# A change to a kernel

A Trainium2 kernel in raw Bass. Each change is traced through the code before it is run; then its result is given, and at the end why.

## The inputs

From the reference program:

~~~python
D_MODEL = 1024
BATCH = 1
SEQ = 512
DEPTH = 1
RWKV_HEAD_DIM = 64
RWKV_HEADS = D_MODEL // (2 * RWKV_HEAD_DIM)
RWKV_WIDTH = RWKV_HEADS * RWKV_HEAD_DIM
DECAY_LORA = 64
ICLR_LORA = 64
GATE_LORA = 128
GN_EPS = 64e-5
N_DIR = 2
DA_HEAD_DIM = 64
DA_HEADS = D_MODEL // (4 * DA_HEAD_DIM)
DA_V_DIM = 2 * DA_HEAD_DIM
DA_QK_WIDTH = DA_HEADS * 2 * DA_HEAD_DIM
DA_V_WIDTH = DA_HEADS * DA_V_DIM
SUBLN_EPS = 1e-5
Q_BLOCK = 128
ROPE_THETA = 500000.0
ROPE_DIM = DA_HEAD_DIM // 4
D_FF = 4 * D_MODEL
PLE_DIM = 256
N_BRANCH = 2
RMS_EPS = 1e-6
RWKV_COLS = 3 * RWKV_WIDTH + N_DIR * DECAY_LORA + N_DIR * ICLR_LORA + GATE_LORA
DA_COLS = 2 * DA_QK_WIDTH + DA_V_WIDTH
GATE_COLS = N_BRANCH * D_MODEL
IN_COLS = RWKV_COLS + DA_COLS + GATE_COLS
CTX_LEN = 256
GRID_W = 64
RET_HEADS = 4
RET_DK = 128
RET_DV = 128
RET_CHUNK = 128
RET_W = RET_HEADS * RET_DV
RET_SCALE = RET_DK ** -0.5
ATT_HEADS = 8
ATT_KV_HEADS = 2
ATT_GROUP = ATT_HEADS // ATT_KV_HEADS
ATT_HD = 64
EPS = 1e-6
def setup_inputs(seed=0):
    out = dict(first_inputs(seed))
    for name, value in second_inputs(seed + 1).items():
        if name != "x":
            out[name + "_2"] = value
    return out
def setup_inputs(seed=0):
    import zlib
    import numpy as np
    out = dict(_drawn_inputs(seed))
    spreads = {}
    factors = {'rwkv_w2': 8.0,
     'rwkv_a2': 7.043,
     'rwkv_k_k': 4.258,
     'rwkv_k_a': 3.56,
     'rwkv_ln_w': 4.355,
     'rwkv_ln_b': 8.0,
     'da_lk1': 5.232,
     'da_lq2': 5.833,
     'da_lk2': 8.0,
     'da_subln_w': 2.758,
     'norm_ple': 8.0,
     'c_ctx_2': 3.975,
     'norm1_g_2': 8.0,
     'norm2_g_2': 22.745,
     'ret_gn_g_2': 8.0,
     'q_norm_g_2': 8.0,
     'k_norm_g_2': 8.0,
     'final_norm_g_2': 7.596}
    for name, (base, spread) in spreads.items():
        noise = np.random.default_rng([zlib.crc32(name.encode()), seed]).standard_normal(out[name].shape)
        drawn = base * np.exp(spread * noise) if base else spread * noise
        out[name] = jnp.asarray(drawn.astype(out[name].dtype))
    for name, factor in factors.items():
        out[name] = (out[name] * factor).astype(out[name].dtype)
    return out
~~~

## The kernel

This version passes the check below. Parts that the changes do not touch are left out, as marked.

~~~python
from contextlib import ExitStack
import numpy as np
import concourse.bass as bass
from concourse import mybir
F32 = mybir.dt.float32
F32R = mybir.dt.float32r
ALU = mybir.AluOpType
ACT = mybir.ActivationFunctionType
AX_X = mybir.AxisListType.X
P = 128
D = 1024
T = 512
TC = 256
KT = D // P
TB = T // P
RW = 512
RT = RW // P
CH = 64
NCH = T // CH
R_TILES = 15
# ... lines 21 to 31 left out
KEYS = TC + T
# ... lines 33 to 68 left out
    before = [lambda row, col: row < col, lambda row, col: row > col]
# ... lines 70 to 91 left out
    row, col = (t // 64).astype(f), (t % 64).astype(f)
# ... lines 93 to 119 left out
TILES = [(name, first + j, kt, split) for name, first, n, kt, split in STREAM for j in range(n)]
# ... lines 121 to 125 left out
MOD_PARTS = 6
# ... lines 127 to 132 left out
class Program:
    def __init__(self, nc, ctx, dram):
        self.nc, self.ctx, self.dram = nc, ctx, dram
        self.pair = [ctx.enter_context(nc.psum_tensor(f"pair{i}", [P, 1024], F32)) for i in range(4)]
        self.bank = [self.pair[i // 2][:, 512 * (i % 2):512 * (i % 2) + 512] for i in range(8)]
# ... lines 138 to 153 left out
    def sem(self, name):
        return self.ctx.enter_context(self.nc.semaphore(name))
# ... lines 156 to 161 left out
    def room(self, start, end):
        at = [self.room_start + 1024 * start]
        def tile(name, shape, dtype=F32):
# ... lines 165 to 167 left out
            here = at[0]
# ... lines 169 to 222 left out
def gemm_block(pr, hi, lo, stages, first_ahead=(), pe_after=nothing, act_after=nothing, dve_after=nothing, sp_after=nothing,
               sp_between=nothing, between=0, behind=nothing, sp_first=nothing, pe_first=nothing, pool_first=nothing, act_first=nothing, dve_first=nothing):
    nc = pr.nc
    order = [(stage, n) for stage in stages for n in range(len(stage.jobs))]
    pr.plan([stage.jobs[n] for stage, n in order])
    first, first_tile, tiles, end = pr.first_job, pr.first_tile, pr.taken - pr.first_tile, pr.taken
    behind()
    batches, at = [], 0
# ... lines 231 to 244 left out
    with nc.Block() as block:
# ... lines 246 to 289 left out
        def _(act):
            split = 0
            def cast():
# ... lines 293 to 298 left out
                cols = TILES[w][2] * P
# ... lines 300 to 309 left out
        def _(dve):
            split = 0
            def low():
# ... lines 313 to 315 left out
                cols = TILES[w][2] * P
# ... lines 317 to 333 left out
        self.pr, self.Q, self.out_hi, self.out_lo = pr, Q, out_hi, out_lo
# ... lines 335 to 366 left out
        for row in (0, 8, 64, 72):
            sp.dma_start(self.turned[row:row + 8, i % 2, :], self.Q[row ^ 8:(row ^ 8) + 8, DA_ORDER[i], :]).then_inc(s[f"swapped{i % 2}"], 16)
    def pe(self, pe, slot, k):
        pr, nc, s, Q = self.pr, self.pr.nc, self.s, self.Q
# ... lines 371 to 421 left out
        pr, nc, s = self.pr, self.pr.nc, self.s
# ... lines 423 to 465 left out
        pr, nc, s, Q, small = self.pr, self.pr.nc, self.s, self.Q, self.small
# ... lines 467 to 493 left out
        pr, nc, s = self.pr, self.pr.nc, self.s
# ... lines 495 to 502 left out
            nc.vector.tensor_scalar(prob[:, 0, :], prob[:, 0, :], w[:, 4:5], None, ALU.mult).then_inc(s["scaled"], 1)
# ... lines 504 to 520 left out
        self.pr, self.jobs, self.Q, self.beside, self.norm, self.x_in, self.consts_in, self.rstd = (
            pr, jobs, Q, beside, norm, x_in, consts_in, rstd)
# ... lines 523 to 574 left out
class Shift(Stage):
    def __init__(self, pr, jobs, U, pad, beside, spill, rstd, gates, activations):
        self.pr, self.jobs, self.U, self.pad, self.beside, self.spill, self.rstd = pr, jobs, U, pad, beside, spill, rstd
        self.gates, self.activations = gates, activations
        self.scaled, self.own, self.added, self.zeroed = (pr.opening("shift_" + k) for k in ("scaled", "own", "added", "zeroed"))
# ... lines 580 to 584 left out
        pr, nc = self.pr, self.pr.nc
# ... lines 586 to 594 left out
    def add(self, dve, n):
        pr, nc, pad, t = self.pr, self.pr.nc, self.pad, RWKV_ORDER[n]
        U = self.U(t)
# ... lines 598 to 622 left out
    def __init__(self, pr, x, x_hi=None, x_lo=None, gain=None):
        self.pr, self.x, self.gain, self.x_hi, self.x_lo = pr, x, gain, x_hi, x_lo
        self.use, self.split = pr.sum_uses, pr.sum_splits
# ... lines 626 to 634 left out
        pr, nc, u = self.pr, self.pr.nc, self.use
# ... lines 636 to 647 left out
        pr = self.pr
# ... lines 649 to 651 left out
        one = pr.sum_sq[:, 0, :] if k == 1 else pr.sum_acc[:, :]
        pr.nc.vector.tensor_tensor(pr.sum_acc[:, :], one, pr.sum_sq[:, k % 2, :], ALU.add).then_inc(pr.sum_added, 1)
    def pool(self, pool):
        pr, nc, u = self.pr, self.pr.nc, self.use
# ... lines 656 to 667 left out
        pr, nc, u = self.pr, self.pr.nc, self.use
# ... lines 669 to 673 left out
        pr, nc, u = self.pr, self.pr.nc, self.use
# ... lines 675 to 677 left out
        pr, nc, u = self.pr, self.pr.nc, self.use
        act.wait_ge(pr.sum_done, u + 1)
        nc.scalar.activation(rstd, pr.bank[7], ACT.Ln, scale=1.0 / D, bias=pr.eps(0)).then_inc(pr.sum_log, 1)
    def finish_exp(self, act, rstd):
        pr, nc, u = self.pr, self.pr.nc, self.use
# ... lines 683 to 691 left out
class HalvedSum:
    HALF = 5
    def __init__(self, pr, name, x, rstd, out_gain, first):
        self.pr, self.x, self.rstd, self.out_gain, self.first = pr, x, rstd, out_gain, first
# ... lines 696 to 701 left out
        self.scaled = pr.sem(f"{name}_scaled")
        self.adds = [i for i, (k, _) in enumerate(self.steps) if 1 <= k < KT - 1]
    def cols(self, half):
# ... lines 705 to 708 left out
    def act(self, act, i, out, count):
        pr, nc = self.pr, self.pr.nc
        k, half = self.steps[i]
        cols = self.cols(half)
# ... lines 713 to 719 left out
        nc.scalar.activation(pr.sum_sq[:, k % 2, cols], self.x[:, k, cols], ACT.Square).then_inc(pr.sum_squared, 1)
        if (k, half) == (self.HALF, 1):
            self.factor(act, 0)
    def factor(self, act, half):
        pr, nc, cols = self.pr, self.pr.nc, self.cols(half)
        act.wait_ge(*self.summed(half + 1))
        nc.scalar.activation(self.rstd[:, cols], pr.bank[7 - half][:, cols], ACT.Ln, scale=1.0 / D, bias=pr.eps(0)).then_inc(pr.sum_log, 1)
        act.wait_ge(*self.log(half + 1))
        nc.scalar.activation(self.rstd[:, cols], self.rstd[:, cols], ACT.Exp, scale=-0.5).then_inc(pr.sum_rstd, 1)
    def pool(self, pool):
        pr, nc = self.pr, self.pr.nc
        for n, i in enumerate(self.adds):
            k, half = self.steps[i]
            cols = self.cols(half)
# ... lines 734 to 737 left out
            nc.gpsimd.tensor_tensor(pr.sum_acc[:, cols], one, pr.sum_sq[:, k % 2, cols], ALU.add).then_inc(pr.sum_added, 1)
    def pe(self, pe, half):
        pr, nc, cols = self.pr, self.pr.nc, self.cols(half)
# ... lines 741 to 743 left out
        nc.tensor.matmul(pr.bank[7 - half][:, cols], pr.c["ones"], pr.sum_sq[:, 1, cols], start=False, stop=True).then_inc(pr.sum_done, 1)
# ... lines 745 to 748 left out
    def scale(self, dve, k, half):
        cols = self.cols(half)
# ... lines 751 to 753 left out
class GainedSum(NormSum):
# ... lines 755 to 760 left out
    def act(self, act, k):
        pr, nc, u = self.pr, self.pr.nc, self.use
        if k == 0:
            for i in range(2):
                nc.scalar.copy(self.x_hi[:, :, 0, TC + i], self.shift).then_inc(self.shift_hi, 1)
# ... lines 766 to 772 left out
        pr, nc = self.pr, self.pr.nc
# ... lines 774 to 783 left out
class Gates:
    JOBS = 16
# ... lines 786 to 790 left out
        self.pr, self.first, self.parts, self.rstd, self.w_hi, self.staged, self.spill = pr, first, parts, rstd, w_hi, staged, spill
        self.hi_made, self.lo_made, self.out, self.stored = (pr.sem("gate_" + k) for k in ("hi", "lo", "out", "stored"))
        self.back = [pr.sem(f"gate_back{i}") for i in range(2)]
        self.tiles, self.point_of, taken = [], {}, 0
# ... lines 795 to 802 left out
    def low_point(self, j):
        at, pair = self.point_of[j] + 3, self.point_of[j] + 3 - self.start_of_pairs
# ... lines 805 to 815 left out
    def pe(self, pe, point):
        pr, nc = self.pr, self.pr.nc
        for at in self.tiles[point]:
# ... lines 819 to 823 left out
            cols = slice(k * P, (k + 1) * P)
# ... lines 825 to 831 left out
    def high(self, act, j):
        pr = self.pr
# ... lines 834 to 836 left out
        pr.nc.scalar.copy(self.w_hi[:, j % 2, :], self.weight(j)).then_inc(self.hi_made, 1)
# ... lines 838 to 841 left out
        pr = self.pr
# ... lines 843 to 846 left out
        pr = self.pr
# ... lines 848 to 859 left out
    def again(self, sp, back):
        sp.wait_ge(self.stored, 16 * (self.JOBS - 1))
        sp.wait_ge(self.pr.job_done, self.pr.last_job[self.first + self.JOBS - 1])
        for i in (1, 0):
            there = slice(8 * i, min(8 * i + 8, self.JOBS - 1))
            sp.dma_start(back[:, there, :], self.spill[:, there, :]).then_inc(self.back[i], 16)
def rwkv_block(pr, U, w_lora, room, spare, gates, back, room_free, earlier):
    nc, c = pr.nc, pr.c
    with ExitStack() as ctx:
# ... lines 869 to 876 left out
        dirs = []
        for d in range(2):
            td = lambda name, shape: t(f"{name}{d}", shape)
            rkb, kh = td("rkb", [P, 2, 3, T]), td("kh", [P, 2, T])
            pin = td("pin", [P, 2, NCH, CH + 1])
            E, R, X = td("e", [P, 8, 64]), td("right", [P, 8, P]), td("x", [P, 8, 64])
            fixed = dict(
                cum=room[:, 4 * d, :], sg=room[:, 4 * d + 1, :], aa=room[:, 4 * d + 2, :], pinv=room[:, 4 * d + 3, :],
# ... lines 885 to 891 stand in the diff
        flat = lambda x: x.rearrange("p q t -> p (q t)")
        TR_BANKS = (6, 7, 2, 6, 7, 2)
        LORA_BANKS = ((2, 7, 5, 6), (2, 7, 6, 2))
        pair_points = [gates.start_of_pairs + gates.PAIR * p for p in range(RT)]
# ... lines 896 to 902 stand in the diff
        def inc(a, d):
# ... lines 904 to 909 stand in the diff
            return pr.pair[3 - d][:, :].rearrange("p (h b a t) -> p h b a t", h=2, b=TB, a=2)[:, :, :, part, :]
        def by_token(which, d):
            return which[:, d, :].unsqueeze(1).unsqueeze(1).to_broadcast([P, 2, TB, 64])
        def by_head(x):
            return x.rearrange("p (h b) t -> p h b t", h=2)
        ORDER = [list(range(NCH)), list(range(NCH))[::-1]]
        heads = [(hh, b) for hh in range(2) for b in range(TB)]
        in_turn = [(b, hh) for b in range(TB) for hh in range(2)]
        rows64 = lambda h: slice(64 * h, 64 * h + 64)
        wide = lambda x: x.unsqueeze(1).to_broadcast([P, 8, 64])
        with nc.Block() as block:
            @block.sync
            def _(sp):
# ... lines 923 to 928 left out
                sp.wait_ge(s["ksum"], RT)
# ... lines 930 to 937 left out
            def _(pe):
# ... lines 939 to 975 left out
                def transposes(p, i):
                    if i % 3 == 0:
                        pe.wait_ge(s["scaled"], 8 * p + 4 * (1 + i // 3))
                    if i == 0 and p:
                        pe.wait_ge(s["rbout"], 2 * p)
                    d, key = i // 3, ("Kt", "Bh", "Kh")[i % 3]
                    if i == 2:
                        pe.wait_ge(s["vout"], p + 1)
                        if p:
                            pe.wait_ge(s["bout"], p)
# ... lines 986 to 991 left out
                def gram(p, d, left):
                    a = dirs[d][p % 2]
                    for b in range(TB):
                        for cc in range(2):
                            cols = slice((2 * b + cc) * CH, (2 * b + cc + 1) * CH)
                            for hh in range(2):
                                at = 512 * hh + P * b
# ... lines 999 to 1007 left out
                def gram_l(p, d):
                    if d == 0:
                        pe.wait_ge(s["trout"], 6 * p + 5)
                    elif p:
                        pe.wait_ge(s["zout"], 14 * p)
# ... lines 1013 to 1025 left out
                def beside(p, slot):
# ... lines 1027 to 1033 left out
                    if slot == 7:
                        pe.wait_ge(s["vout"], min(p + 2, RT))
                        pe.wait_ge(s["bonus"], p + 1)
                        nc.tensor.matmul(pr.bank[2], c["head_ones"], ks, start=True, stop=True).then_inc(s["bsum"], 1)
# ... lines 1038 to 1041 left out
                for d in range(2):
                    gram_l(0, d)
                    gates.pe(pe, 17 + d)
# ... lines 1045 to 1051 stand in the diff
                            if p == 0:
                                pe.wait_ge(gates.out, 3)
                            for d, a in both(p):
                                pe.wait_ge(s["x0"], 2 * p + d + 1)
                                for q in range(8):
                                    for r in range(2):
                                        last = nc.tensor.matmul(pr.bank[d][rows64(r), q * 64:(q + 1) * 64], a["Lc"][rows64(r), q, :],
                                                                a["X"][rows64(r), q, :], start=True, stop=True)
# ... lines 1060 to 1079 left out
                        else:
                            pe.wait_ge(s["eout"], 2 * u + 2)
                            pe.wait_ge(s["yt"], 2 * (4 * p + lev - 1))
                            for q in range(8):
                                for d, a in both(p):
                                    left, right = (a["Y"], a["E"]) if lev < 5 else (a["E"], a["Y"])
# ... lines 1086 to 1099 left out
                    for q in range(8):
                        for d, a in both(p):
                            for r in range(2):
                                last = nc.tensor.matmul(pr.pair[2 + d][rows64(r ^ d), q * P:(q + 1) * P], a["Y64"][rows64(r), q, :],
                                                        a["R"][rows64(r), q, :], start=True, stop=True)
                            if q == 7:
                                last.then_inc(s["n"], 1)
                    gates.pe(pe, point + 10)
                    for d, a in both(p):
# ... lines 1109 to 1127 stand in the diff
                        for b, hh in in_turn:
                            for cc in range(2):
                                at = 512 * cc + 256 * d + 64 * b
                                last = nc.tensor.matmul(pr.pair[3][rows64(hh), at:at + 64], a["N"][rows64(cc), hh * TB + b, 64:128],
                                                        a["A1"][rows64(cc), hh * TB + b, :], start=True, stop=True)
                        last.then_inc(s["rb"], 1)
                    gates.pe(pe, point + 12)
                    fixed_parts = [(b, hh, d, a, k) for b in range(TB) for d, a in both(p) for k in range(2) for hh in range(2)]
                    for i in range(NCH - 1):
                        for d, a in both(p):
                            at = ORDER[d][i]
                            if i == 0:
                                pe.wait_ge(s["phiout"], 2 * p + d + 1)
                                pe.wait_ge(s["zero"], 2 * p + d + 1)
                                pe.wait_ge(s["psiout"], 4 * p + 2 * d + 2)
                            else:
                                pe.wait_ge(s["zout"], 14 * p + 2 * (i - 1) + d + 1)
                            for hh in range(2):
                                last = nc.tensor.matmul(pr.bank[4 + d][rows64(hh), (i % 4) * 64:(i % 4 + 1) * 64],
                                                        a["Phi"][rows64(hh), 4 * (at % 2) + at // 2, :], a["Z"][rows64(hh), at, :],
                                                        start=True, stop=True)
                            last.then_inc(s["step"], 1)
                        for b, hh, d, a, k in fixed_parts[5 * i:5 * (i + 1)]:
                            q, h = hh * TB + b, rows64(hh)
# ... lines 1152 to 1158 stand in the diff
                        gates.pe(pe, point + 13 + i)
                        if i in (1, 2, 3) and p + 1 < RT:
# ... lines 1161 to 1164 left out
                    if p + 1 < RT:
                        gram_l(p + 1, 1)
# ... lines 1167 to 1180 stand in the diff
            def _(act):
                def squares(p):
                    if p:
                        act.wait_ge(s["scaled"], 8 * p)
                        act.wait_ge(s["bk"], 2 * p)
                    nc.scalar.activation(rinv, U[:, 4 + p, :], ACT.Square, scale=pr.param("k_k")(p)).then_inc(s["kksq"], 1)
                    nc.scalar.mul(kk[:, :], U[:, 4 + p, :], pr.param("k_k")(p)).then_inc(s["kkr"], 1)
                def key_rate(p, d):
                    a = dirs[d][p % 2]
# ... lines 1190 to 1193 left out
                def sigmoids(p, m):
                    key, prm = (("sg", "w0"), ("aa", "a0"))[m]
                    if p:
                        act.wait_ge(s["scaled"], 8 * p)
                        act.wait_ge(s["ksum"], p)
# ... lines 1199 to 1202 left out
                def values(p):
                    act.wait_ge(s["vtr"], p + 1)
                    nc.scalar.copy(v_tokens[:, p % 2], pr.bank[2].rearrange("p (b t) -> p b t", b=TB)).then_inc(s["vout"], 1)
# ... lines 1206 to 1211 left out
                def exps(p, d):
                    a = dirs[d][p % 2]
                    act.wait_ge(s["cum"], 2 * p + d + 1)
                    if p >= 2:
                        act.wait_ge(s["zout"], 14 * (p - 1))
# ... lines 1217 to 1251 left out
                def transposed(p, i):
# ... lines 1253 to 1260 left out
                    if i == 3:
                        nc.scalar.copy(dst[64:128], src[0:64])
                        nc.scalar.copy(dst[0:64], src[64:128]).then_inc(s["trout"], 1)
                    else:
                        nc.scalar.copy(dst, src).then_inc(s["trout"], 1)
                def beside(p, slot):
                    if p + 1 < RT:
                        prepare(p + 1, slot)
                    if slot == 7:
                        for d, a in both(p):
                            act.wait_ge(s["mv"], 2 * p + d + 1)
                            nc.scalar.copy(a["R"][:, :, 0:64], pr.bank[6 - 2 * d].rearrange("p (q t) -> p q t", q=8)).then_inc(s["mvout"], 1)
# ... lines 1273 to 1278 left out
                for p, point in enumerate(pair_points):
                    for lev in range(1, 5):
# ... lines 1281 to 1283 left out
                        for d, a in both(p):
                            act.wait_ge(s["px"], 2 * u + d + 1)
                            nc.scalar.copy(flat(a["X"][:, :, :]), pr.bank[d]).then_inc(s["xout"], 1)
# ... lines 1287 to 1290 left out
                    for d, a in both(p):
                        act.wait_ge(s["y5"], 2 * p + d + 1)
                        nc.scalar.copy(flat(a["Y64"][:, :, :]), pr.bank[d]).then_inc(s["y64"], 1)
                    gates.act(act, point + 9)
                    for d, a in both(p):
                        act.wait_ge(s["n"], 2 * p + d + 1)
                        act.wait_ge(s["gram"], 4 * (p + 1))
                        nc.scalar.mul(a["N"], pr.pair[2 + d][:, :].rearrange("p (q t) -> p q t", q=8), -1.0).then_inc(s["nout"], 1)
                    for i in range(10, 14):
                        gates.act(act, point + i)
                    for i in range(6):
                        gates.act(act, point + 14 + i)
                        if i < 3 and p + 1 < RT:
# ... lines 1304 to 1312 stand in the diff
                def back(d):
                    return slice(None, None, -1) if d else slice(None)
                def key_max(p):
                    dve.wait_ge(s["kksum"], p + 1)
                    nc.vector.tensor_scalar(rinv, pr.bank[2 if p else 4], 1e-24, None, ALU.max).then_inc(s["kkmax"], 1)
                def decay_sums(p, d):
                    a = dirs[d][p % 2]
# ... lines 1320 to 1324 left out
                def key_rates(p, d):
# ... lines 1326 to 1332 left out
                    nc.vector.tensor_tensor(a["sg"], a["sg"], U[:, 4 + p, :], ALU.mult).then_inc(s["prep"], 1)
                def keys(p):
# ... lines 1335 to 1340 left out
                    for d, a in both(p):
                        nc.vector.tensor_tensor(a["aa"], kk[:, :], a["aa"], ALU.mult).then_inc(s["bk"], 1)
                def scaled(p, d):
                    a, r = dirs[d][p % 2], U[:, p, :]
                    dve.wait_ge(s["exps"], 4 * p + 2 * d + 2)
                    dve.wait_ge(s["bk"], 2 * p + d + 1)
                    nc.vector.tensor_tensor(chunks(a["Rt"]), chunks(r), inc(a, d), ALU.mult).then_inc(s["scaled"], 1)
# ... lines 1348 to 1353 stand in the diff
                        dve.wait_ge(s["bsum"], p)
                    nc.vector.tensor_tensor(ks, a0["sg"], a1["sg"], ALU.add).then_inc(s["ksum"], 1)
                    dve.wait_ge(s["ksum"], p + 1)
                    nc.vector.scalar_tensor_tensor(ks, ks, pr.param("r_k")(p), U[:, p, :], ALU.mult, ALU.mult)\
                        .then_inc(s["bonus"], 1)
                def prepare_first():
# ... lines 1360 to 1369 left out
                    keys(0)
                    scaled(0, 0)
# ... lines 1372 to 1377 stand in the diff
                def bonus(p):
                    dve.wait_ge(s["bsum"], p + 1)
                    nc.vector.tensor_tensor(U[:, 4 + p, :], pr.bank[2], U[:, 8 + p, :], ALU.mult).then_inc(s["bout"], 1)
                def masked(p, d):
                    a = dirs[d][p % 2]
                    dve.wait_ge(s["gram"], 4 * p + d + 1)
                    nc.vector.tensor_tensor(by_head(a["Lc"][:, :, :]), gram_part(d, 1), by_token(strict, d), ALU.mult).then_inc(s["li"], 1)
                def added(p, d):
                    a = dirs[d][p % 2]
# ... lines 1387 to 1399 left out
                def beside(p, lev):
                    more = p + 1 < RT
# ... lines 1402 to 1413 left out
                    elif lev == 4:
                        if more:
                            decay_sums(p + 1, 1)
                    else:
                        if more:
                            for d in range(2):
                                key_rates(p + 1, d)
                            keys(p + 1)
                        bonus(p)
# ... lines 1423 to 1428 stand in the diff
                dve.wait_ge(s["ones"], 4)
                prepare_first()
                for d in range(2):
# ... lines 1432 to 1434 left out
                for p, point in enumerate(pair_points):
                    for lev in range(1, 6):
# ... lines 1437 to 1445 left out
                        if lev < 5:
                            for d, a in both(p):
# ... lines 1448 to 1452 left out
                                    nc.vector.transpose(flat(a["Y"][64:128, :, :]), flat(a["X"][0:64, :, :])).then_inc(s["yt"], 1)
                            gates.dve(dve, point + 2 * lev - 1)
# ... lines 1455 to 1460 stand in the diff
                                                halves[:, :, 0:256].rearrange("p cc (b t) -> p cc b t", b=TB),
                                                c["ident64"].unsqueeze(1).unsqueeze(1).to_broadcast([P, 2, TB, 64]), ALU.add)\
                            .then_inc(s["phiout"], 1)
                        for cc in range(2):
# ... lines 1465 to 1471 stand in the diff
                    gates.dve(dve, point + 11)
                    gates.dve(dve, point + 12)
                    for i in range(NCH - 1):
                        for d, a in both(p):
                            at, nxt = ORDER[d][i], ORDER[d][i + 1]
                            dve.wait_ge(s["step"], 14 * p + 2 * i + d + 1)
# ... lines 1478 to 1484 stand in the diff
                            if i == 1:
                                key_sum(p + 1)
# ... lines 1487 to 1491 left out
                                first_factors(p + 1, 0)
                        if i == 0:
# ... lines 1494 to 1501 stand in the diff
                        added(p + 1, 1)
                        first_factors(p + 1, 1)
        return s
class GroupedAttention:
    def __init__(self, pr, A, B, out_hi, out_lo, room, spare):
        self.pr, self.A, self.B, self.out_hi, self.out_lo = pr, A, B, out_hi, out_lo
# ... lines 1508 to 1540 left out
        pr, nc, c, s = self.pr, self.pr.nc, self.pr.c, self.s
# ... lines 1542 to 1566 left out
    def act_values(self, act):
        pr, nc, s = self.pr, self.pr.nc, self.s
        act.wait_ge(s["vtr"], 1)
        nc.scalar.copy(self.vN[:, 0:CTX_T, :], pr.bank[5][:, 0:TC].rearrange("p (k t) -> p k t", k=CTX_T)).then_inc(s["vout"], 1)
        nc.scalar.copy(self.vN[:, CTX_T:KEY_T, :], pr.bank[3].rearrange("p (k t) -> p k t", k=TB)).then_inc(s["vout"], 1)
# ... lines 1572 to 1584 left out
        pr, nc, s = self.pr, self.pr.nc, self.s
# ... lines 1586 to 1609 left out
    def pe_steps(self, pe, steps, last_head, result_out):
        pr, nc, c, s = self.pr, self.pr.nc, self.pr.c, self.s
        N = len(self.steps)
        for n in steps:
# ... lines 1614 to 1645 left out
            if 1 <= n <= N:
                m = n - 1
                for g in range(2):
# ... lines 1649 to 1654 left out
                    for k in range(KEY_T):
                        at = KEYS * g + k * P
                        last = nc.tensor.transpose(pr.bank[4 + at // 512][:, at % 512:at % 512 + P], self.prob[:, m % 2, g, k * P:(k + 1) * P], c["ident"])
                    last.then_inc(s["tr"], 1)
    def act_steps(self, act, last_head, cast):
        pr, nc, c, s = self.pr, self.pr.nc, self.pr.c, self.s
        N = len(self.steps)
        for n in range(N + 2):
# ... lines 1663 to 1672 left out
            if n >= 2 and (n - 2) % TB == TB - 1:
                i = (n - 2) // TB
                act.wait_ge(s["pv"], n - 1)
                nc.scalar.copy(self.out_hi[:, i, :], pr.bank[7]).then_inc(s["hi"], 1)
            if 1 <= n <= N:
# ... lines 1678 to 1680 left out
                for part in range(2):
                    act.wait_ge(s["tr"], 2 * m + part + 1)
                    nc.scalar.copy(self.probT[:, m % 2, 1024 * part:1024 * part + 512], pr.bank[4 + 2 * part]).then_inc(s["tra"], 1)
            last_head(n)
    def dve_steps(self, dve, last_head, low):
        pr, nc, c, s = self.pr, self.pr.nc, self.pr.c, self.s
        N = len(self.steps)
# ... lines 1688 to 1721 left out
class Decays:
# ... lines 1723 to 1726 left out
        self.pr, self.V = pr, V
# ... lines 1728 to 1759 left out
    def turn(self, dve, i, evicted):
# ... lines 1761 to 1766 left out
        for half in range(2):
            here, there = slice(64 * half, 64 * half + 64), slice(64 - 64 * half, 128 - 64 * half)
# ... lines 1769 to 1799 left out
    def common(self, dve, h):
        nc, both = self.pr.nc, self.strip[:, h % 2, 384:512]
# ... lines 1802 to 1805 left out
def second_attention(pr, V, W, A, B, a_hi, a_lo, o, sq, decays, low, high, room, spare):
# ... lines 1807 to 1809 left out
    if True:
# ... lines 1811 to 1821 left out
        if True:
# ... lines 1823 to 1956 left out
            def dve_work(dve, low):
# ... lines 1958 to 1989 left out
                for h in range(H):
# ... lines 1991 to 1994 left out
                    for i in range(TB):
# ... lines 1996 to 1999 left out
                        at = 384 - P * i
# ... lines 2001 to 2024 left out
class RwkvOut:
    def __init__(self, pr, U, u_gate, g2, rstd, y_hi, y_lo):
        self.pr, self.U, self.u_gate, self.g2, self.rstd, self.y_hi, self.y_lo = pr, U, u_gate, g2, rstd, y_hi, y_lo
# ... lines 2028 to 2032 left out
    def pe(self, pe, n):
        pr, nc, U = self.pr, self.pr.nc, self.U
# ... lines 2035 to 2053 left out
    def act(self, act, n):
        pr, nc, U = self.pr, self.pr.nc, self.U
# ... lines 2056 to 2070 left out
    def dve(self, dve, n):
        pr, nc, U = self.pr, self.pr.nc, self.U
# ... lines 2073 to 2092 left out
        self.pr, self.jobs, self.G, self.gates, self.o_back, self.beside, self.load = pr, jobs, G, gates, o_back, beside, load
        self.sigmoid, self.scaled = pr.sem("merge_sig"), pr.sem("merge_da")
# ... lines 2095 to 2119 left out
        self.pr, self.jobs, self.G, self.da, self.m_hi, self.m_lo = pr, jobs, G, da, m_hi, m_lo
        self.scaled, self.summed, self.hi, self.lo = (pr.sem("merge_" + k) for k in ("rwkv", "sum", "hi", "lo"))
# ... lines 2122 to 2153 left out
    def __init__(self, pr, name, x, moving, norm, gate=None, x_in=None, ready_sem=None):
        self.pr, self.x, self.norm, self.gate, self.x_in, self.ready_sem = pr, x, norm, gate, x_in, ready_sem
# ... lines 2156 to 2193 left out
class Modulation:
    def __init__(self, pr, cc, spread, room):
        self.pr, self.cc, self.spread = pr, cc, spread
# ... lines 2197 to 2199 left out
        self.sums = room("mod_sums", [P, MOD_PARTS + 2, 32])
# ... lines 2201 to 2213 left out
    def add(self, dve, n):
        nc, total = self.pr.nc, len(self.steps)
        for j in range(min(total, total * n // self.spread), min(total, total * (n + 1) // self.spread)):
            part, k, row = self.steps[j]
# ... lines 2218 to 2239 left out
    def reduce(self, pe, combo):
        pe.wait_ge(self.summed, combo + 1)
        pe.wait_ge(self.made, 1)
        part, row = self.combos[combo]
        at = MOD_PARTS * KT * row + KT * part
# ... lines 2245 to 2250 left out
        pr, nc = self.pr, self.pr.nc
        n = MOD_PARTS * KT
        dve.wait_ge(self.reduced, len(self.combos))
        for row, m in ((0, n), (1, 2 * KT)):
# ... lines 2255 to 2257 left out
        for i, (row, part, gain) in enumerate(((0, 1, "norm1"), (1, 1, "norm1"), (0, 4, "norm2"))):
# ... lines 2259 to 2268 left out
class FeedForward(Stage):
    halved = 0
    def __init__(self, pr, name, x, moving, f_hi, f_lo, relu, sq, norm, gate=None, modulation=None, mod_from=None, of=None, beside=None):
        self.beside, self.early = beside, nothing
        self.pr, self.x, self.f_hi, self.f_lo, self.relu, self.sq = pr, x, f_hi, f_lo, relu, sq
        self.norm, self.gate, self.modulation, self.mod_from, self.of = norm, gate, modulation, mod_from, of
        self.relu_made, self.sq_made, self.hi, self.lo, self.added = (pr.sem(f"{name}_{k}") for k in ("relu", "sq", "hi", "lo", "added"))
        order = self.order = [(kind, g, j, half) for i, (kind, g) in enumerate(ff_order()) for j in range(8)
# ... lines 2277 to 2287 left out
        if modulation is not None:
            for part, row in modulation.combos:
                step = modulation.steps.index((part, KT - 1, row))
                n = min(m for m in range(len(order)) if len(modulation.steps) * (m + 1) // modulation.spread > step)
                self.due.append(n + 4)
    def cols(self, half):
# ... lines 2294 to 2329 left out
        kind, g, j, half = self.order[n]
# ... lines 2331 to 2388 left out
        self.pr, self.x, self.sq, self.rstd, self.hi, self.lo = pr, x, sq, rstd, hi, lo
# ... lines 2390 to 2401 left out
        for i, half in enumerate((4, 2, 1)):
# ... lines 2403 to 2430 left out
        self.pr, self.x, self.of, self.modulation, self.context = pr, x, of, modulation, context
# ... lines 2432 to 2438 left out
        pr, nc = self.pr, self.pr.nc
# ... lines 2440 to 2450 left out
        pr, nc = self.pr, self.pr.nc
# ... lines 2452 to 2475 left out
        pr, nc, x, sig = self.pr, self.pr.nc, self.x, self.sig
# ... lines 2477 to 2504 left out
        pr, nc = self.pr, self.pr.nc
# ... lines 2506 to 2514 left out
class SecondIn(Stage):
    FIRST = 3
# ... lines 2517 to 2519 left out
        self.pr, self.x, self.ple, self.context, self.y, self.a_hi, self.a_lo, self.factor = pr, x, ple, context, y, a_hi, a_lo, factor
        lat, con = split_parts(a_hi, a_lo, KT), split_parts(context.hi, context.lo, KT)
        both = [n for n in tiles if n in ctx_dests][:self.FIRST]
        order = [(n, True) for n in both] + [(n, False) for n in both]
# ... lines 2524 to 2526 left out
        self.order, self.dests, self.ctx_dests, self.scales = order, dests, ctx_dests, scales
# ... lines 2528 to 2536 left out
        pr, nc = self.pr, self.pr.nc
# ... lines 2538 to 2551 left out
        pr, nc = self.pr, self.pr.nc
# ... lines 2553 to 2578 left out
        pr, nc = self.pr, self.pr.nc
# ... lines 2580 to 2644 left out
        pr, nc = self.pr, self.pr.nc
# ... lines 2646 to 2662 left out
        pr, nc = self.pr, self.pr.nc
# ... lines 2664 to 2678 left out
        u, half = self.ups[n], self.order[n][3]
# ... lines 2680 to 2690 left out
        pr = Program(nc, ctx, dram)
# ... lines 2692 to 2940 left out
~~~

## The check

Each version is built for the chip and then run in the instruction-level simulator with its race detector on. The run must end, and the outputs must be finite and agree with the reference within bounds. A version can fail by a data race, a semaphore race, a deadlock, NaN or inf, wrong values, a read of memory that it has not written, or a refusal by the build. The simulator fills memory that was never written with NaN and refuses most reads of bytes that still belong to an earlier tile.

## Change 1, to the kernel above

~~~diff
--- before.py
+++ after.py
@@ -885,7 +885,8 @@
                 Lc=td("lc", [P, 8, 64]), X=X, E=E, Y=td("y", [P, 8, 64]), Y64=X, R=R,
                 M=R[:, :, 0:64], A1=td("ma1", [P, 8, 64]), A2=td("ma2", [P, 8, 64]),
                 Phi=R[:, :, 0:64], Z=E, BhN=td("bhn", [P, TB, P]), KhN=td("khn", [P, TB, P]))
-            dirs.append([dict(fixed, pin=pin[:, j], Rt=rkb[:, j, 0, :], Kt=rkb[:, j, 1, :], Bh=rkb[:, j, 2, :], RK=rkb[:, j, 0:2, :],
+            ends = td("ends", [P, 2, NCH]) if d else None
+            dirs.append([dict(fixed, pin=pin[:, j], ends=ends[:, j] if d else None, Rt=rkb[:, j, 0, :], Kt=rkb[:, j, 1, :], Bh=rkb[:, j, 2, :], RK=rkb[:, j, 0:2, :],
                               Kh=kh[:, j, :], Rb=kh[:, j, :], N=rkb[:, j, 1:3, :].rearrange("p a (q t) -> p (a q) t", t=P))
                          for j in range(2)])
         both = lambda p: [(d, dirs[d][p % 2]) for d in range(2)]
@@ -896,7 +897,7 @@
         names = ("const", "kkr", "kksq", "kksum", "kkmax", "kklog", "rinv", "kk", "lora", "sig", "ones", "rate", "prep", "cum", "bk", "exps",
                  "vtr", "vout", "tr", "trout", "gram", "a1", "a2", "m", "li", "y0", "x0", "m1", "eout", "px", "xout", "yt",
                  "y5", "y64", "mv", "mvout", "n", "nout", "pp", "phiout", "psiout",
-                 "rb", "rbout", "step", "zout", "fixed", "y", "yo", "ksum", "bonus", "bsum", "bout", "scaled", "zero")
+                 "rb", "rbout", "ends", "yhalf", "step", "zout", "fixed", "y", "yo", "ksum", "bonus", "bsum", "bout", "scaled", "zero")
         s = pr.stage_sems("rw_", names)
         def ex(a, d):
             return a["pin"][:, :, d:d + CH]
@@ -904,6 +905,8 @@
             return a["pin"][:, :, 1 - d:1 - d + CH]
         def chunks(x):
             return x.rearrange("p (n t) -> p n t", n=NCH)
+        def decay_ends(a, d, cols):
+            return a["ends"][:, cols].unsqueeze(2) if d else a["pin"][:, cols, CH:CH + 1]
         def heads_of(pair, first):
             return pair[:, :].rearrange("p (h x) -> p h x", h=2)[:, :, first:first + 256].rearrange("p h (b t) -> p h b t", b=TB)
         def gram_part(d, part):
@@ -1045,7 +1048,7 @@
                 gates.pe(pe, 19)
                 for p, point in enumerate(pair_points):
                     if p:
-                        pe.wait_ge(s["yo"], 2 * p)
+                        pe.wait_ge(s["yo"], p)
                     for lev in range(1, 6):
                         u = 5 * p + lev - 1
                         if lev == 1:
@@ -1109,19 +1112,19 @@
                         pe.wait_ge(s["nout"], 2 * p + d + 1)
                         out = pr.pair[2 - 2 * d]
                         for b, hh in in_turn:
-                            q, h = hh * TB + b, rows64(hh)
+                            q, h, there = hh * TB + b, rows64(hh), rows64(hh ^ d)
                             for cc in range(2):
                                 at = 512 * cc + 64 * b
-                                nc.tensor.matmul(out[h, at:at + 64], a["N"][rows64(cc), q, 64:128], a["BhN"][rows64(cc), b, h],
+                                nc.tensor.matmul(out[there, at:at + 64], a["N"][rows64(cc), q, 64:128], a["BhN"][rows64(cc), b, h],
                                                  start=True, stop=True)
                         for b in range(TB):
                             for part in range(2):
                                 for hh in range(2):
-                                    q, h = hh * TB + b, rows64(hh)
+                                    q, h, there = hh * TB + b, rows64(hh), rows64(hh ^ d)
                                     for cc in range(2):
                                         at, r = 512 * cc + 256 + 64 * b, rows64(cc)
                                         left, right = ((a["KhN"][r, b, h], vN[r, b, h]), (a["BhN"][r, b, h], a["N"][r, q, 0:64]))[part]
-                                        last = nc.tensor.matmul(out[h, at:at + 64], left, right, start=(part == 0), stop=(part == 1))
+                                        last = nc.tensor.matmul(out[there, at:at + 64], left, right, start=(part == 0), stop=(part == 1))
                         last.then_inc(s["pp"], 1)
                     gates.pe(pe, point + 11)
                     for d, a in both(p):
@@ -1152,7 +1155,8 @@
                             for cc in range(2):
                                 r = rows64(cc)
                                 left, right = ((vN[r, b, h], a["A2"]), (a["N"][r, q, 0:64], a["A1"]))[k]
-                                last = nc.tensor.matmul(pr.bank[1 - cc][h, 64 * b:64 * b + 64], left, right[r, q, :],
+                                at = CH * (2 * b + cc)
+                                last = nc.tensor.matmul(pr.bank[1 - cc][h, at:at + CH], left, right[r, q, :],
                                                         start=(b == 0 and d == 0 and k == 0), stop=False, skip_group_check=True)
                         if i == 6:
                             last.then_inc(s["fixed"], 1)
@@ -1167,14 +1171,13 @@
                     pe.wait_ge(s["rbout"], 2 * p + 2)
                     pe.wait_ge(s["zout"], 14 * p + 14)
                     pe.wait_ge(s["fixed"], p + 1)
-                    for b in range(TB):
-                        for cc in range(2):
-                            for d, a in both(p):
-                                for hh in range(2):
-                                    last = nc.tensor.matmul(pr.bank[1 - cc][rows64(hh), 64 * b:64 * b + 64],
-                                                            a["Z"][rows64(hh), 2 * b + cc, :],
-                                                            a["Rb"][rows64(hh), (2 * b + cc) * CH:(2 * b + cc + 1) * CH],
-                                                            start=False, stop=(d == 1), skip_group_check=True)
+                    for n in range(NCH):
+                        tokens = slice(CH * n, CH * n + CH)
+                        for d, a in both(p):
+                            for hh in range(2):
+                                half = hh ^ d
+                                last = nc.tensor.matmul(pr.bank[1 - half][rows64(hh), tokens], a["Z"][rows64(half), n, :],
+                                                        a["Rb"][rows64(half), tokens], start=False, stop=True, skip_group_check=True)
                     last.then_inc(s["y"], 1)
                     gates.pe(pe, point + 20)
             @block.scalar
@@ -1304,9 +1307,7 @@
                             transposed(p + 1, 2 * i)
                             transposed(p + 1, 2 * i + 1)
                     act.wait_ge(s["y"], p + 1)
-                    for cc in range(2):
-                        nc.scalar.copy(U[:, p, :].rearrange("p (b cc t) -> p b cc t", b=TB, cc=2)[:, :, cc, :],
-                                       pr.bank[1 - cc][:, 0:256].rearrange("p (b t) -> p b t", b=TB)).then_inc(s["yo"], 1)
+                    nc.scalar.copy(U[:, p, :], pr.bank[0]).then_inc(s["yhalf"], 1)
                     gates.act(act, point + 20)
             @block.vector
             def _(dve):
@@ -1348,6 +1349,10 @@
                     nc.vector.tensor_tensor(chunks(a["Kt"]), chunks(kk[:, :]), ex(a, d), ALU.mult).then_inc(s["scaled"], 1)
                     nc.vector.tensor_tensor(a["Kh"], a["sg"], a["pinv"], ALU.mult).then_inc(s["scaled"], 1)
                     nc.vector.tensor_tensor(a["Bh"], a["aa"], a["pinv"], ALU.mult).then_inc(s["scaled"], 1)
+                def ends_across(p):
+                    a = dirs[1][p % 2]
+                    for h in range(2):
+                        nc.vector.tensor_copy(a["ends"][rows64(1 - h), :], a["pin"][rows64(h), :, 0]).then_inc(s["ends"], 1)
                 def key_sum(p):
                     (_, a0), (_, a1) = both(p)
                     if p:
@@ -1372,6 +1377,7 @@
                     for point in range(7, 11):
                         gates.dve(dve, point)
                     scaled(0, 1)
+                    ends_across(0)
                     for point in range(11, gates.start_of_pairs):
                         gates.dve(dve, point)
                     key_sum(0)
@@ -1423,6 +1429,7 @@
                         if more:
                             for d in range(2):
                                 scaled(p + 1, d)
+                            ends_across(p + 1)
                 for d in range(2):
                     for j in range(2):
                         nc.vector.memset(dirs[d][j]["pin"][:, :, (CH if d else 0):(CH if d else 0) + 1], 1.0).then_inc(s["ones"], 1)
@@ -1455,6 +1462,8 @@
                     gates.dve(dve, point + 10)
                     for d, a in both(p):
                         dve.wait_ge(s["pp"], 2 * p + d + 1)
+                        if d:
+                            dve.wait_ge(s["ends"], 2 * p + 2)
                         nc.vector.memset(a["Z"][:, ORDER[d][0], :], 0.0).then_inc(s["zero"], 1)
                         halves = pr.pair[2 - 2 * d][:, :].rearrange("p (cc x) -> p cc x", cc=2)
                         nc.vector.tensor_tensor(a["Phi"][:, :, :].rearrange("p (cc b) t -> p cc b t", cc=2),
@@ -1465,7 +1474,7 @@
                             lo_b, hi_b = (0, 4 if cc == 0 else 3) if d == 0 else (0 if cc == 1 else 1, 4)
                             step = 1 if d == 0 else -1
                             slots = a["Z"][:, 2 * lo_b + cc + step:2 * (hi_b - 1) + cc + step + 1:2, :]
-                            ends = a["pin"][:, 2 * lo_b + cc:2 * (hi_b - 1) + cc + 1:2, CH * (1 - d):CH * (1 - d) + 1]
+                            ends = decay_ends(a, d, slice(2 * lo_b + cc, 2 * (hi_b - 1) + cc + 1, 2))
                             psi = halves[:, cc, 256:512].rearrange("p (b t) -> p b t", b=TB)
                             nc.vector.tensor_tensor(slots, psi[:, lo_b:hi_b, :], ends.to_broadcast([P, hi_b - lo_b, 64]), ALU.mult)\
                                 .then_inc(s["psiout"], 1)
@@ -1478,7 +1487,7 @@
                             if i == 0:
                                 dve.wait_ge(s["psiout"], 4 * p + 2 * d + 2)
                             nc.vector.scalar_tensor_tensor(a["Z"][:, nxt, :], pr.bank[4 + d][:, (i % 4) * 64:(i % 4 + 1) * 64],
-                                                           a["pin"][:, at, CH * (1 - d):CH * (1 - d) + 1], a["Z"][:, nxt, :],
+                                                           decay_ends(a, d, slice(at, at + 1))[:, 0, :], a["Z"][:, nxt, :],
                                                            ALU.mult, ALU.add).then_inc(s["zout"], 1)
                         gates.dve(dve, point + 13 + i)
                         if p + 1 < RT:
@@ -1494,8 +1503,15 @@
                             dve.wait_ge(s["rb"], 2 * p + 2)
                             order = "p (b cc t) -> p cc b t"
                             for d, a in both(p):
-                                nc.vector.tensor_tensor(a["Rb"].rearrange(order, b=TB, cc=2), a["Rt"].rearrange(order, b=TB, cc=2),
-                                                        heads_of(pr.pair[3], 256 * d), ALU.add).then_inc(s["rbout"], 1)
+                                out, r, more = (x.rearrange(order, b=TB, cc=2) if i < 2 else heads_of(pr.pair[3], 256 * d)
+                                                for i, x in enumerate((a["Rb"], a["Rt"], None)))
+                                if d == 0:
+                                    nc.vector.tensor_tensor(out, r, more, ALU.add).then_inc(s["rbout"], 1)
+                                else:
+                                    nc.vector.tensor_tensor(out[64:128], r[0:64], more[0:64], ALU.add)
+                                    nc.vector.tensor_tensor(out[0:64], r[64:128], more[64:128], ALU.add).then_inc(s["rbout"], 1)
+                    dve.wait_ge(s["yhalf"], p + 1)
+                    nc.vector.tensor_tensor(U[:, p, :], U[:, p, :], pr.bank[1], ALU.add).then_inc(s["yo"], 1)
                     gates.dve(dve, point + 20)
                     if p + 1 < RT:
                         masked(p + 1, 1)
~~~

### Trace

1. The hunks, in order:
   - `ends` tile [P, 2, 8] F32 for d=1 only: 64 bytes per partition, one slot per `j`.
   - New semaphores "ends" and "yhalf".
   - New `decay_ends`.
   - PE pair start: `yo` threshold 2p becomes p.
   - `pp` matmuls: output partitions become `rows64(hh ^ d)` in `pr.pair[2 - 2 * d]`.
   - `fixed` matmuls: column becomes `CH * (2b+cc)` in `bank[1 - cc]`.
   - Final y loop: over n, d, hh, with `half = hh ^ d`, into `bank[1 - half]`.
   - ACT: one copy of bank 0 to `U[:, p, :]`, increments `yhalf`.
   - DVE `ends_across`, called in `prepare_first` and `beside`.
   - A DVE wait on "ends" before the d=1 psi work.
   - psi and zout use `decay_ends`.
   - `Rb` for d=1 is written with its halves swapped.
   - DVE adds bank 1 to `U`, increments `yo`.

2. Allocation and names. `ends[:, j]` is [P, 8], and the conditional keeps `ends=None` for d=0. `decay_ends(a, 0, cols)` reads `a["pin"][:, cols, CH:CH+1]`, the old expression with d=0. For d=1 the old column was CH*(1-1)=0, and `ends` takes `a["pin"][..., 0]`. Growth is 64 bytes; the arena's limit stands in lines left out. The semaphore names go through `stage_sems`, also left out.

3. psi shapes for d=1. With cc=0, lo_b=1 and hi_b=4, `slice(2, 7, 2)` gives chunks 2, 4, 6, which is three as `hi_b - lo_b` requires. With cc=1, lo_b=0, `slice(1, 8, 2)` gives 1, 3, 5, 7. `unsqueeze(2)` yields [P, n, 1], which broadcasts to 64. In the scan `[:, 0, :]` gives [P, 1], a legal per-partition scalar at partition 0.

4. Does `ends_across(p)` read pin after it is written? It follows `scaled(p, 1)`, which waits `exps >= 4p + 4`: 4 for p=0, 16 for p=3. That covers the d=1 part, and `inc(a, 1)` is pin columns 0 to 63, so column 0 is already a read covered by that wait. The copies put head h at rows `64(1-h)`: one SBUF input, 64 partitions, legal starts 0 and 64.

5. Is `ends` read before it lands? Each call increments twice. p=0 reaches 2; the call for p+1, inside `beside(p, ...)`, raises it to 2p+4. The psi wait is `2 * p + 2`, after the DVE's own copies for p; the wait covers the same-engine visibility hazard that the Trainium skill's VectorE page describes. The scan reads come later on the same engine. Slot j=p%2 is rewritten for p+2 only after the DVE's wait `yhalf >= p+1`, which follows `y` and so PE's wait `zout 14p+14`, pair p's last scan. Can ACT overwrite pin under the copy? `exps(p)` for p>=2 waits `zout >= 14(p-1)`, later in DVE order than `ends_across(p-2)`. Closed.

6. The swapped state for d=1. `pp` places head hh at `rows64(hh ^ 1)`, for both the Phi part and the psi part. The zero memset covers all partitions; the Phi add covers all partitions with `ident64`. The step multiplies `Phi[rows64(hh)]` by `Z[rows64(hh)]` into `bank[5][rows64(hh)]`, so each half stays within itself. `ends` carries the same swap. For d=0, `hh ^ 0` is unchanged. The scan is consistent.

7. `pp` accumulation: for one (b, hh, cc), part 0 has start and part 1 follows. Between them come only the other head's quadrants or the other cc's bank. No start in that bank × quadrant clears the pending bits. Row tile cc still writes only bank cc of the pair, so different row tiles do not share a bank.

8. `Rb` swap. `rb` writes pair 3 at `rows64(hh)`, unswapped. DVE writes `out[64:128]` from `r[0:64]` and `more[0:64]`, then the opposite half. Each has one SBUF and one PSUM input at equal starts, and only the output moves. Does aliasing spoil this? `Rb` is `kh[:, j, :]` and `Rt` is `rkb[:, j, 0, :]`, separate buffers. The generator yields exactly three items with the current d. The first half carries no increment; the second does. VectorE is strict FIFO in the Trainium skill's TensorE page, and the instruction drain keeps the second from finishing ahead of the first. `rbout` remains 2 per pair, matching the PE wait `2 * p + 2`.

9. Final y by hand, n=0. d=0, hh=0: half 0, bank 1, partitions 0-63. d=0, hh=1: half 1, bank 0, 64-127. d=1, hh=0: half 1, bank 0, 0-63; `Z[64:128]` and `Rb[64:128]` hold head 0. d=1, hh=1: half 0, bank 1, 64-127, holding head 1. So every chunk and head gets d=0 in one bank and d=1 in the other. n=7 uses columns 448-511.

10. Are the written bits right? `pp` d=1 used all of pair 0, leaving bits set. The fixed starts at b=0, d=0, k=0 run for hh=0 and 1 and both cc: banks 1 and 0, all four quadrants. The Trainium skill's PSUM page says such a start clears the whole 2 KiB bank in those quadrants. Later fixed matmuls have no start. For even n bank 1 holds fixed data and accumulates, while bank 0 has clear bits and is overwritten by its single final write. Odd n reverses this. Bank 0 plus bank 1 is therefore the full sum on all 512 columns, none unwritten.

11. Row tiles in banks 0 and 1: fixed uses rows cc into bank 1-cc; final uses rows `half` into bank 1-half. Bank 0 always comes from rows 64-127 and bank 1 from rows 0-63. No two row tiles meet in a bank. The fixed parts total 4·2·2·2=32, and seven trips of five cover 32, with the last two at i=6.

12. Evacuation. ACT waits `y >= p+1`, copies bank 0 and increments `yhalf`; DVE waits `yhalf >= p+1`, then reads `U` and bank 1. The PE-to-DVE order on bank 1 holds through `y` then `yhalf`. The add has one PSUM input. `yo` is now 1 per pair; at pair p PE waits p, so p=1 needs 1 and p=3 needs 3. Both readers are finished before `bank[d]` is rewritten. Other uses of `yo` could only be in lines left out.

13. Can the new DVE wait form a cycle? DVE reaches it after the seven scan trips and both `rbout`. PE's y needs `rbout`, `zout 14p+14`, `fixed`, and `gram_l(p+1, 1)`, whose printed wait is `zout`. ACT before the copy does `transposed(p+1, ...)` and gate points up to 19. The DVE work held back is gate point 20, `masked(p+1, 1)`, `added` and `first_factors`, which belong to later work. No printed wait before y needs them.

14. Weighing: no printed line gives a race, stale bits, swapped head mismatch or cycle. The riskiest new access is the DVE read of all of bank 1, including even-odd columns with no fixed sum. It is closed by `start=(b == 0 and d == 0 and k == 0)` clearing the bank and by `dve.wait_ge(s["yhalf"], p + 1)`. What remains is the unseen uses of `yo`, the 64 bytes, and two semaphores. The forecast is a pass.

Verdict before the run: it passes the check (chance of passing: 86 in 100).

### Result

The version passed the check. It also gave the right result on a Trainium2 chip.

## Why change 1 passed

A near version failed with a data race:

~~~text
PsumBankConflict: PSUM bank conflict (core 0): PE WRITE(pair0) and the earlier PE WRITE(pair0) both use PSUM bank 0, partitions 0-31, and nothing orders them: the earlier instruction is PE instruction #1751 and engine PE is only synchronized with PE instructions through #1716. PSUM collision: two Tensor Engine matmuls from different row tiles (stationary operands at SBUF partitions 64 and 0, tiling mode 64x64) write the same PSUM bank quadrant (partitions 0-63 and 0-63) without ordering. The PE array runs different row tiles of one tiling mode concurrently; on trn2 this is NRT error 1004 (PSUM_COLLISION) at 4 or more fp32 columns per matmul and silently wrong sums at 1-2 columns.
[cut]
~~~

From that version to this one (the hunks that bear on the fault; 2 others are left out):

~~~diff
--- before.py
+++ after.py
@@ -1156,5 +1156,6 @@
                                 r = rows64(cc)
                                 left, right = ((vN[r, b, h], a["A2"]), (a["N"][r, q, 0:64], a["A1"]))[k]
-                                last = nc.tensor.matmul(pr.bank[1 - cc][h, 64 * b:64 * b + 64], left, right[r, q, :],
+                                at = CH * (2 * b + cc)
+                                last = nc.tensor.matmul(pr.bank[1 - cc][h, at:at + CH], left, right[r, q, :],
                                                         start=(b == 0 and d == 0 and k == 0), stop=False, skip_group_check=True)
                         if i == 6:
@@ -1171,14 +1172,11 @@
                     pe.wait_ge(s["zout"], 14 * p + 14)
                     pe.wait_ge(s["fixed"], p + 1)
-                    for b in range(TB):
-                        for turn in range(2):
-                            for d, a in both(p):
-                                cc = turn ^ d
-                                for hh in range(2):
-                                    here = rows64(hh ^ d)
-                                    last = nc.tensor.matmul(pr.bank[1 - cc][rows64(hh), 64 * b:64 * b + 64],
-                                                            a["Z"][here, 2 * b + cc, :],
-                                                            a["Rb"][here, (2 * b + cc) * CH:(2 * b + cc + 1) * CH],
-                                                            start=False, stop=(turn == 1), skip_group_check=True)
+                    for n in range(NCH):
+                        tokens = slice(CH * n, CH * n + CH)
+                        for d, a in both(p):
+                            for hh in range(2):
+                                half = hh ^ d
+                                last = nc.tensor.matmul(pr.bank[1 - half][rows64(hh), tokens], a["Z"][rows64(half), n, :],
+                                                        a["Rb"][rows64(half), tokens], start=False, stop=True, skip_group_check=True)
                     last.then_inc(s["y"], 1)
                     gates.pe(pe, point + 20)
@@ -1310,7 +1308,5 @@
                             transposed(p + 1, 2 * i + 1)
                     act.wait_ge(s["y"], p + 1)
-                    for cc in range(2):
-                        nc.scalar.copy(U[:, p, :].rearrange("p (b cc t) -> p b cc t", b=TB, cc=2)[:, :, cc, :],
-                                       pr.bank[1 - cc][:, 0:256].rearrange("p (b t) -> p b t", b=TB)).then_inc(s["yo"], 1)
+                    nc.scalar.copy(U[:, p, :], pr.bank[0]).then_inc(s["yhalf"], 1)
                     gates.act(act, point + 20)
             @block.vector
@@ -1515,4 +1511,6 @@
                                     nc.vector.tensor_tensor(out[64:128], r[0:64], more[0:64], ALU.add)
                                     nc.vector.tensor_tensor(out[0:64], r[64:128], more[64:128], ALU.add).then_inc(s["rbout"], 1)
+                    dve.wait_ge(s["yhalf"], p + 1)
+                    nc.vector.tensor_tensor(U[:, p, :], U[:, p, :], pr.bank[1], ALU.add).then_inc(s["yo"], 1)
                     gates.dve(dve, point + 20)
                     if p + 1 < RT:
~~~

The easiest place to break was the final y loop, because direction 1 now keeps its two heads swapped across partitions. For it, `half = hh ^ d` makes the operand rows differ from the output rows. The deciding rule, in the message and the PSUM skill page, is that different row tiles of one tiling mode may not write one bank and quadrant unordered.

In the near version `cc = turn ^ d` chose the bank while `rows64(hh ^ d)` chose the rows. At turn 0, d=1, hh=0, rows 64-127 write bank 0, partitions 0-63. At turn 1, d=0, hh=0, rows 0-63 write the same place with no wait between. The message gives bank 0 and rows 64 and 0; this is likely its pair, since it maps no instruction number to a line.

Here `pr.bank[1 - half]` ties the bank to the row tile: rows 64-127 always go to bank 0, rows 0-63 to bank 1. The fixed parts already obey this, with `rows64(cc)` into `pr.bank[1 - cc]`.

Each bank now holds part of every token's sum. `at = CH * (2 * b + cc)` therefore gives each chunk its own columns, and DVE adds bank 1 after ACT's copy of bank 0, ordered by `yhalf`. The earlier kernel read `Z` and `Rb` at `rows64(hh)`, the output's own half, with `fixed` waited for first.

The trace in hindsight. Step 11 decided it, and step 10 closed the written bits that the split sum relies on. Step 8 has weak ground: "the instruction drain keeps the second from finishing ahead". The VectorE page says a next op that is not held starts earlier; the firmer ground is that the second write's output starts in another quadrant than the first's, so it is held. In step 11, "Bank 0 always comes from rows 64-127 and bank 1 from rows 0-63" holds only among the fixed and final writes: it leaves out the change of row tile in both banks between `pp` at d=1 and the fixed parts; the `phiout` and `psiout` waits order it. Steps 2, 12 and 13 rest partly on left-out lines: the arena limit, `stage_sems`, other uses of `yo`, gate waits. The pass settles these for this build, and the chip result was right.

To carry over. When a change makes a matmul's operand rows differ from its output rows, list (row tile, bank, output partitions) for every matmul, and check that no bank and quadrant gets two row tiles of one tiling mode with nothing between them that proves the earlier write complete.
